# Output projection phase: earlier weight feed, later residual loads, PSUM bank order, and the second layer's residual affine moved to VectorE

A Trainium2 kernel in Tile, reviewed for correctness before it was run.

## The reference

~~~python
import math
import jax, jax.numpy as jnp
from jax import lax
import numpy as np
D_MODEL = 2048
BATCH = 1
SEQ = 128
DEPTH = 2
DEC_BATCH = 1
DEC_SEQ = 512
PAST_LEN = 128
GRID_W = 64
D_MIX = D_MODEL
ATT_HEADS = 8
ATT_KV_HEADS = 2
GQA_GROUP = ATT_HEADS // ATT_KV_HEADS
HEAD_DIM = 128
ATT_WIDTH = ATT_HEADS * HEAD_DIM
KV_WIDTH = ATT_KV_HEADS * HEAD_DIM
WINDOW = 128
ATT_BLOCK = 128
ROPE_BASE = 10000.0
HG_HEADS = 4
HG_DK = 128
HG_DV = 128
HG_KW = HG_HEADS * HG_DK
HG_WIDTH = HG_HEADS * HG_DV
HG_CHUNK = 32
GATE_EPS = 1e-6
CV_WIDTH = D_MIX - ATT_WIDTH - HG_WIDTH
CONV_TAPS = 31
SPLITS = (ATT_WIDTH, KV_WIDTH, KV_WIDTH, ATT_WIDTH,
          HG_KW, HG_WIDTH, HG_KW, HG_KW, HG_WIDTH,
          CV_WIDTH, CV_WIDTH, CV_WIDTH)
SPLIT_POINTS = tuple(int(s) for s in np.cumsum(SPLITS)[:-1])
D_IN = int(sum(SPLITS))
ALPHA = float((2 * DEPTH) ** 0.25)
BETA = float((8 * DEPTH) ** -0.25)
NEG = -1e30
kernel_name = "hymba_hgrn2_swa_conformer_dit_step"
F32 = jnp.float32
def layer_norm(x, w, b, eps=1e-5):
    xf = x.astype(F32)
    mu = jnp.mean(xf, axis=-1, keepdims=True)
    var = jnp.mean(jnp.square(xf - mu), axis=-1, keepdims=True)
    return ((xf - mu) * lax.rsqrt(var + eps) * w.astype(F32) + b.astype(F32)).astype(x.dtype)
def rms_norm(x, w, eps=1e-6):
    xf = x.astype(F32)
    return xf * lax.rsqrt(jnp.mean(xf * xf, axis=-1, keepdims=True) + eps) * w.astype(F32)
def axial_rope(x):
    seq_len = x.shape[1]
    rows = seq_len // GRID_W
    row = jnp.broadcast_to(jnp.arange(rows)[:, None], (rows, GRID_W)).reshape(-1)
    col = jnp.broadcast_to(jnp.arange(GRID_W)[None, :], (rows, GRID_W)).reshape(-1)
    half = HEAD_DIM // 2
    nf = half // 2
    inv = ROPE_BASE ** (-jnp.arange(nf, dtype=F32) / nf)
    def rot(xp, pos):
        ang = pos.astype(F32)[:, None] * inv[None, :]
        cos = jnp.cos(ang)[None, :, None, :]
        sin = jnp.sin(ang)[None, :, None, :]
        x1 = xp[..., :nf].astype(F32)
        x2 = xp[..., nf:].astype(F32)
        return jnp.concatenate([x1 * cos - x2 * sin, x2 * cos + x1 * sin], axis=-1)
    return jnp.concatenate([rot(x[..., :half], row), rot(x[..., half:], col)], axis=-1).astype(x.dtype)
def sink_softmax(logits, sink):
    s = jnp.broadcast_to(sink[:, :, None, None], logits.shape[:-1] + (1,))
    p = jax.nn.softmax(jnp.concatenate([logits, s], axis=-1), axis=-1)
    return p[..., :-1]
def context_attention(q, k, v, sink):
    B, L, H, D = q.shape
    nq = L // ATT_BLOCK
    scale = D ** -0.5
    qb = q.reshape(B, nq, ATT_BLOCK, ATT_KV_HEADS, GQA_GROUP, D).transpose(1, 0, 2, 3, 4, 5)
    def one_block(qblk):
        s = jnp.einsum('bqkgd,bckd->bkgqc', qblk, k).astype(F32) * scale
        p = sink_softmax(s, sink).astype(v.dtype)
        return jnp.einsum('bkgqc,bckd->bqkgd', p, v)
    o = lax.map(one_block, qb)
    return o.transpose(1, 0, 2, 3, 4, 5).reshape(B, L, H * D)
def latent_attention(q, k, v, ck, cv, sink):
    B, S, H, D = q.shape
    nb = S // ATT_BLOCK
    scale = D ** -0.5
    qb = q.reshape(B, nb, ATT_BLOCK, ATT_KV_HEADS, GQA_GROUP, D)
    pad = ((0, 0), (ATT_BLOCK, ATT_BLOCK), (0, 0), (0, 0))
    kb = jnp.pad(k, pad).reshape(B, nb + 2, ATT_BLOCK, ATT_KV_HEADS, D)
    vb = jnp.pad(v, pad).reshape(B, nb + 2, ATT_BLOCK, ATT_KV_HEADS, D)
    kl = jnp.concatenate([kb[:, :nb], kb[:, 1:nb + 1], kb[:, 2:]], axis=2)
    vl = jnp.concatenate([vb[:, :nb], vb[:, 1:nb + 1], vb[:, 2:]], axis=2)
    qpos = jnp.arange(S).reshape(nb, ATT_BLOCK)
    kpos = jnp.arange(nb)[:, None] * ATT_BLOCK - ATT_BLOCK + jnp.arange(3 * ATT_BLOCK)[None, :]
    mask = ((jnp.abs(qpos[:, :, None] - kpos[:, None, :]) <= WINDOW)
            & (kpos[:, None, :] >= 0) & (kpos[:, None, :] < S))
    s_loc = jnp.einsum('bnqkgd,bnrkd->bnkgqr', qb, kl).astype(F32) * scale
    s_loc = jnp.where(mask[None, :, None, None, :, :], s_loc, NEG)
    s_ctx = jnp.einsum('bnqkgd,bckd->bnkgqc', qb, ck.astype(q.dtype)).astype(F32) * scale
    p = sink_softmax(jnp.concatenate([s_loc, s_ctx], axis=-1), sink).astype(v.dtype)
    r = 3 * ATT_BLOCK
    o = (jnp.einsum('bnkgqr,bnrkd->bnqkgd', p[..., :r], vl)
         + jnp.einsum('bnkgqc,bckd->bnqkgd', p[..., r:], cv.astype(v.dtype)))
    return o.reshape(B, S, H * D)
def hgrn2_chunk_scan(q, k, v, logf, s0):
    B, L, H, DK = q.shape
    DV = v.shape[-1]
    n = L // HG_CHUNK
    def chunks(t):
        return t.reshape(B, n, HG_CHUNK, H, t.shape[-1]).transpose(1, 0, 3, 2, 4)
    causal = jnp.tril(jnp.ones((HG_CHUNK, HG_CHUNK), dtype=bool))
    def step(S, inp):
        qc, kc, vc, gc = inp
        G = jnp.cumsum(gc, axis=2)
        inter = jnp.einsum('bhtd,bhde->bhte', qc * jnp.exp(G), S)
        diff = jnp.where(causal[None, None, :, :, None],
                         G[:, :, :, None, :] - G[:, :, None, :, :], NEG)
        A = jnp.einsum('bhtd,bhtsd,bhsd->bhts', qc, jnp.exp(diff), kc)
        intra = jnp.einsum('bhts,bhse->bhte', A, vc)
        g_last = G[:, :, -1:, :]
        S_new = (jnp.exp(g_last[:, :, 0, :])[..., None] * S
                 + jnp.einsum('bhsd,bhse->bhde', kc * jnp.exp(g_last - G), vc))
        return S_new, inter + intra
    s_fin, o = lax.scan(step, s0.astype(F32), (chunks(q), chunks(k), chunks(v), chunks(logf)))
    o = o.transpose(1, 0, 3, 2, 4).reshape(B, L, H, DV)
    return o, s_fin
def hgrn2_branch(hq, hi, hf_f, hf_b, lb_f, lb_b, norm_w, s0_f, s0_b):
    B, L, _ = hq.shape
    q = jax.nn.silu(hq.astype(F32)).reshape(B, L, HG_HEADS, HG_DK) * (HG_DK ** -0.5)
    v = hi.astype(F32).reshape(B, L, HG_HEADS, HG_DV)
    def gates(hf, lb):
        lb = lb.astype(F32).reshape(HG_HEADS, HG_DK)
        one_minus_f = (1.0 - lb) * jax.nn.sigmoid(-hf.astype(F32).reshape(B, L, HG_HEADS, HG_DK))
        logf = jnp.log1p(-jnp.minimum(one_minus_f, 1.0 - GATE_EPS))
        return one_minus_f, logf
    k_f, g_f = gates(hf_f, lb_f)
    k_b, g_b = gates(hf_b, lb_b)
    o_f, s_f = hgrn2_chunk_scan(q, k_f, v, g_f, s0_f)
    o_b, s_b = hgrn2_chunk_scan(q[:, ::-1], k_b[:, ::-1], v[:, ::-1], g_b[:, ::-1], s0_b)
    o = o_f + o_b[:, ::-1]
    o = rms_norm(o, norm_w.reshape(HG_HEADS, HG_DV))
    return o.reshape(B, L, HG_WIDTH).astype(hq.dtype), jnp.stack([s_f, s_b], axis=1)
def conv_branch(ha, hb, w, b, ln_w, ln_b):
    u = ha * jax.nn.sigmoid(hb)
    y = lax.conv_general_dilated(u, w[:, None, :].astype(u.dtype), window_strides=(1,),
                                 padding=[(CONV_TAPS // 2, CONV_TAPS // 2)],
                                 dimension_numbers=('NWC', 'WIO', 'NWC'),
                                 feature_group_count=CV_WIDTH) + b.astype(u.dtype)
    return jax.nn.silu(layer_norm(y, ln_w, ln_b))
def modulation(cond, ada_w_l, ada_b_l):
    m = jax.nn.silu(cond) @ ada_w_l + ada_b_l
    return jnp.split(m, 3, axis=-1)
def trunk_layer(x, shift, scale, gate, w_in_l, w_out_l, ln_w_l, ln_b_l, sink_l, lb_l, hg_norm_l,
                conv_w_l, conv_b_l, conv_ln_w_l, conv_ln_b_l, ctx):
    B, L, _ = x.shape
    h = x * (1 + scale) + shift
    z = h @ w_in_l
    aq, ak, av, ag, hq, hi, hff, hfb, hgate, ca, cb, cgate = jnp.split(z, SPLIT_POINTS, axis=-1)
    q = aq.reshape(B, L, ATT_HEADS, HEAD_DIM)
    k = ak.reshape(B, L, ATT_KV_HEADS, HEAD_DIM)
    v = av.reshape(B, L, ATT_KV_HEADS, HEAD_DIM)
    sink = sink_l.astype(F32).reshape(ATT_KV_HEADS, GQA_GROUP)
    if ctx is None:
        att = context_attention(q, k, v, sink)
        s0 = jnp.zeros((B, 2, HG_HEADS, HG_DK, HG_DV), F32)
    else:
        ctx_k, ctx_v, s0 = ctx
        att = latent_attention(axial_rope(q), axial_rope(k), v, ctx_k, ctx_v, sink)
    hg_out, s_fin = hgrn2_branch(hq, hi, hff, hfb, lb_l[0], lb_l[1], hg_norm_l, s0[:, 0], s0[:, 1])
    cv_out = conv_branch(ca, cb, conv_w_l, conv_b_l, conv_ln_w_l, conv_ln_b_l)
    mix = jnp.concatenate([att * jax.nn.silu(ag), hg_out * jax.nn.silu(hgate),
                           cv_out * jax.nn.silu(cgate)], axis=-1)
    out = mix @ w_out_l
    x_new = layer_norm(ALPHA * x + gate * out, ln_w_l, ln_b_l)
    return x_new, k, v, s_fin.astype(x.dtype)
def setup_inputs(seed: int = 0) -> dict:
    key = jax.random.key(seed)
    ks = jax.random.split(key, 20)
    def nrm(k, shape, s):
        return s * jax.random.normal(k, shape, F32)
    col_scales = (1.0, 1.0, BETA, 1.0, 1.0, BETA, 1.0, 1.0, 1.0, BETA, 1.0, 1.0)
    col_scale = jnp.concatenate([jnp.full((n,), s, F32) for n, s in zip(SPLITS, col_scales)])
    return {
        "x_prompt": nrm(ks[0], (BATCH, SEQ, D_MODEL), 1.0),
        "x_sample": nrm(ks[1], (DEC_BATCH, DEC_SEQ, D_MODEL), 1.0),
        "cache_k": nrm(ks[2], (DEC_BATCH, DEPTH, PAST_LEN, ATT_KV_HEADS, HEAD_DIM), 1.0),
        "cache_v": nrm(ks[3], (DEC_BATCH, DEPTH, PAST_LEN, ATT_KV_HEADS, HEAD_DIM), 1.0),
        "state_hgrn": nrm(ks[4], (DEC_BATCH, DEPTH, 2, HG_HEADS, HG_DK, HG_DV), 0.5),
        "c": nrm(ks[5], (DEC_BATCH, D_MODEL), 1.0),
        "c_ctx": nrm(ks[6], (D_MODEL,), 1.0),
        "ada_w": nrm(ks[7], (DEPTH, D_MODEL, 3 * D_MODEL), 0.5 * D_MODEL ** -0.5),
        "ada_b": nrm(ks[8], (DEPTH, 3 * D_MODEL), 0.02),
        "w_in": nrm(ks[9], (DEPTH, D_MODEL, D_IN), D_MODEL ** -0.5) * col_scale,
        "w_out": nrm(ks[10], (DEPTH, D_MIX, D_MODEL), BETA * D_MIX ** -0.5),
        "attn_sink": nrm(ks[11], (DEPTH, ATT_HEADS), 0.5),
        "hg_lower_bounds": nrm(ks[12], (2, DEPTH, HG_KW), 0.5),
        "hg_norm_w": 1.0 + nrm(ks[13], (DEPTH, HG_WIDTH), 0.02),
        "conv_w": nrm(ks[14], (DEPTH, CONV_TAPS, CV_WIDTH), CONV_TAPS ** -0.5),
        "conv_b": nrm(ks[15], (DEPTH, CV_WIDTH), 0.02),
        "conv_ln_w": 1.0 + nrm(ks[16], (DEPTH, CV_WIDTH), 0.02),
        "conv_ln_b": nrm(ks[17], (DEPTH, CV_WIDTH), 0.02),
        "ln_w": 1.0 + nrm(ks[18], (DEPTH, D_MODEL), 0.02),
        "ln_b": nrm(ks[19], (DEPTH, D_MODEL), 0.02),
    }
def reference(x_prompt, x_sample, cache_k, cache_v, state_hgrn, c, c_ctx, ada_w, ada_b, w_in, w_out,
              attn_sink, hg_lower_bounds, hg_norm_w, conv_w, conv_b, conv_ln_w, conv_ln_b, ln_w, ln_b):
    lbs = jax.nn.softmax(hg_lower_bounds.astype(F32), axis=1)
    lbs = jnp.cumsum(lbs, axis=1) - lbs[:, :1]
    y_prompt = x_prompt
    ks_, vs_, ss_ = [], [], []
    for l in range(DEPTH):
        shift, scale, gate = modulation(c_ctx, ada_w[l], ada_b[l])
        y_prompt, k_l, v_l, s_l = trunk_layer(
            y_prompt, shift, scale, gate, w_in[l], w_out[l], ln_w[l], ln_b[l], attn_sink[l], lbs[:, l],
            hg_norm_w[l], conv_w[l], conv_b[l], conv_ln_w[l], conv_ln_b[l], None)
        ks_.append(k_l)
        vs_.append(v_l)
        ss_.append(s_l)
    new_cache_k = jnp.stack(ks_, axis=1)
    new_cache_v = jnp.stack(vs_, axis=1)
    new_state_hgrn = jnp.stack(ss_, axis=1)
    y_sample = x_sample
    for l in range(DEPTH):
        shift, scale, gate = modulation(c, ada_w[l], ada_b[l])
        y_sample, _, _, _ = trunk_layer(
            y_sample, shift[:, None, :], scale[:, None, :], gate[:, None, :], w_in[l], w_out[l],
            ln_w[l], ln_b[l], attn_sink[l], lbs[:, l], hg_norm_w[l], conv_w[l], conv_b[l],
            conv_ln_w[l], conv_ln_b[l], (cache_k[:, l], cache_v[:, l], state_hgrn[:, l]))
    return (y_prompt, y_sample, new_cache_k, new_cache_v, new_state_hgrn)
_drawn_inputs = setup_inputs
def setup_inputs(seed=0):
    import zlib
    import numpy as np
    out = dict(_drawn_inputs(seed))
    spreads = {}
    factors = {'cache_k': 8.0,
     'cache_v': 8.0,
     'state_hgrn': 8.0,
     'attn_sink': 64.0,
     'hg_norm_w': 53.177,
     'conv_b': 8.0,
     'conv_ln_w': 188.657,
     'conv_ln_b': 186.12}
    for name, (base, spread) in spreads.items():
        noise = np.random.default_rng([zlib.crc32(name.encode()), seed]).standard_normal(out[name].shape)
        drawn = base * np.exp(spread * noise) if base else spread * noise
        out[name] = __import__('jax').numpy.asarray(drawn.astype(out[name].dtype))
    for name, factor in factors.items():
        out[name] = (out[name] * factor).astype(out[name].dtype)
    return out
~~~

## The kernel before

This version passed the check below.

Parts that the change does not touch are left out, as marked.

~~~python
import numpy as np
from collections import deque
from contextlib import ExitStack
import concourse.bass as bass
import concourse.tile as tile
from concourse import mybir
from concourse._compat import with_exitstack
F32 = mybir.dt.float32
F32R = mybir.dt.float32r
BF16 = mybir.dt.bfloat16
U8 = mybir.dt.uint8
AF = mybir.ActivationFunctionType
ALU = mybir.AluOpType
AX = mybir.AxisListType
P = 128
D = 2048
KT = 16
T = 640
TT = 5
DEPTH = 2
ALPHA = float((2 * DEPTH) ** 0.25)
SC = 128.0 ** -0.5
CLAMP = 1.0 - 1e-6
NEG = -1e30
TAPS = 31
UW = 15 + 128 + 15 + 512 + 15
AW = 128 + 15 + 512
SLOT = 688
OFF = {"aq": 0, "ak": 1024, "av": 1280, "ag": 1536, "hq": 2560, "hi": 3072, "hff": 3584,
       "hfb": 4096, "hgate": 4608, "ca": 5120, "cb": 5632, "cgate": 6144}
NTILES = ([(n, j) for j in range(4) for n in ("hff", "hfb", "hi", "hq")]
# ... lines 32 to 36 left out
NN = len(NTILES)
LO0, LO1 = (0, 1, 2, 3), ()
RY = 2
NDV = 1408
W0 = 4
WN = (0, 3, 4)
CY = 5
RWO = 1.0
WKEEP = 3
FL = 3
HF = 3
WLA, WLH = 3, 3
LNA = 4
QY = 3
NPW = 3
# ... lines 52 to 54 left out
AY = 2
LNI = 2
LNP = ((1, 3), (1, 3), (), (), ())
GROUPS = [(0, 512), (512, 512), (1024, 512), (1536, 256), (1792, 256)]
SM = {}
# ... lines 60 to 64 left out
SMW = _o
ADAD = [(0, 2), (1, 1), (1, 0), (1, 2)]
RATE = ((1.0, 0.85, 0.5, 1.2), (0.5, 0.5, 0.0, 0.8))
BLOCK = object()
# ... lines 69 to 77 left out
class Slots(Free):
# ... lines 79 to 82 left out
    def take(self, dt=None):
        t, dt = self.f.popleft(), dt or self.dt
        if t not in self.cur or self.cur[t][0] != dt:
            ap = self.pool.tile([P, self.w], dt, name=t)
            self.cur[t] = (dt, ap)
            self.tag[ap.tensor.name] = t
        return self.cur[t][1]
    def get(self, dt=None):
        while not self.f:
            yield BLOCK
# ... lines 93 to 99 left out
def cap(ap, off, dims):
    return bass.AP(tensor=ap.tensor, offset=ap.offset + off, ap=[ap.ap[0]] + [list(d) for d in dims])
@with_exitstack
def trunk(ctx: ExitStack, tc: tile.TileContext, A: dict):
    nc = tc.nc
    act, dve, pool, pe, sync = nc.scalar, nc.vector, nc.gpsimd, nc.tensor, nc.sync
    sb = ctx.enter_context(tc.tile_pool(name="sb", bufs=1))
    psp = ctx.enter_context(tc.tile_pool(name="psp", bufs=1, space=bass.MemoryType.PSUM))
    drp = ctx.enter_context(tc.tile_pool(name="drp", bufs=1, space=bass.MemoryType.DRAM))
    ctx.enter_context(tc.manual_schedule())
    def new(name, shape, dt=F32):
        return sb.tile(shape, dt, name=name)
    HH = new("HH", [P, TT, KT, P], F32R)
    HL = new("HL", [P, TT, KT, P], F32R)
    RAW = Slots(sb, "raw", 8, 512)
    WH = Slots(sb, "wh", 16, 512, F32R)
    S = Slots(sb, "s", 9, SLOT)
# ... lines 117 to 135 left out
    ATS = [new(f"ats{i}", [P, 4]) for i in range(4)]
    bst = [new(f"bst{i}", [P, 8, 6]) for i in range(5)]
    mv = [new(f"mv{i}", [P, 4]) for i in range(2)]
    zt = [psp.tile([P, 1024], F32, name=f"z{i}") for i in range(2)]
    mb = [psp.tile([P, 512], F32, name=f"m{i}") for i in range(4)]
    ZP = Free(zt)
    M = Free(mb)
    crow = drp.tile([8, 2, 256], F32, name="crow")
    gsc = drp.tile([2, 2, D], F32, name="gsc")
    n0 = drp.tile([T, D], F32, name="n0")
    def region(name, side, tiles):
        p = tc.alloc_tile_pool(name=name, bufs=1, side=side, reuse_waits="tile")
        def make(n, w, dt=F32):
            return p.tile([P, w], dt, name=name + n)
        return p, make, {n: make(n, w) for n, w in tiles}
    SIDE = ("left", "right")
    HGT = (("kt", 2 * T), ("gg", 2 * T), ("q", T), ("v", T))
# ... lines 153 to 166 left out
    def close_layer(l):
        for p in (ar[l, 0], ar[l, 1], outs[l]):
            p[0].release()
    sync.dma_start(out=sm, in_=A["small"])
    sync.dma_start(out=ident, in_=A["ident"])
    pool.memset(scanm, 1.0)
    pool.tensor_copy(ones, scanm[:, 0:P])
    pool.memset(scanm[:, 0:T:128], 0.0)
    zd = {0: Zd.take()}
    pool.memset(zd[0], 0.0)
    pool.memset(eps5, 1e-5)
    pool.memset(eps6, 1e-6)
    scs = S.take()
    scond = scs[:, 0:512].rearrange("p (k c) -> p k c", c=32)
    pool.memset(scs[:, 0:512], 0.0)
    act.activation(scond[:, :, 0:2], sm[:, SM["cond"]:SM["cond"] + 32].rearrange("p (k c) -> p k c", c=2), AF.Silu)
    crs = S.take()
    sync.dma_start(out=crs[0:16, 0:256], in_=A["condr"])
    act.activation(crs[0:16, 0:256], crs[0:16, 0:256], AF.Silu)
    pool.dma_start(out=crow.rearrange("a c k -> (a c) k"), in_=crs[0:16, 0:256])
# ... lines 187 to 192 left out
    def load_consts():
        sync.dma_start(out=cos, in_=A["cos"])
        sync.dma_start(out=sin, in_=A["sin"])
        for t, n, w in ((amask, "amask", 640), (cmask, "cmask", 128)):
            s = S.take()
            sync.dma_start(out=s[:, 0:w], in_=A[n])
            dve.tensor_copy(t, s[:, 0:w])
            S.put(s)
    active = []
    flags = set()
    def wait(*fs):
        while not all(f in flags for f in fs):
            yield BLOCK
    adaq = deque()
    hold = set()
    KEEP = [0]
    credit = [0.0]
    def pump_ada():
        while adaq:
            try:
                return next(adaq[0]) is not BLOCK
            except StopIteration:
                adaq.popleft()
        return False
    def pump(n, rate=0.0):
        credit[0] += rate
        while credit[0] >= 1.0:
            credit[0] -= 1.0
            pump_ada()
# ... lines 222 to 232 left out
    def pump_until(cond):
        while not cond():
            if pump(1) == 0 and not pump_ada() and not cond():
                raise RuntimeError("blocked")
    def split(hi, lo, src, lo_eng=None, hi_eng=None):
        if hi_eng:
            hi_eng.tensor_copy(hi, src)
        else:
            act.copy(hi, src)
        (lo_eng or dve).tensor_tensor(lo, src, hi.bitcast(F32), op=ALU.subtract)
    def split_add(hi, lo, r):
        act.copy(hi, r)
# ... lines 245 to 249 left out
    def ada_pe(jobs, raws, after):
        tiles = [(jb, kq) for jb in jobs for kq in range(4)]
        fly = deque()
        nxt = 0
        for (part, nch), kq in tiles:
            while nxt < len(tiles) and raws:
                (p2, n2), k2 = tiles[nxt]
                r = raws.popleft()
                sync.dma_start(out=r, in_=A["adaw0"][p2, n2, k2])
                fly.append(r)
                nxt += 1
                if nxt == W0:
# ... lines 262 to 266 left out
            for g in range(4):
                pe.matmul(bank[32 * g:32 * g + 32, 0:256], lhsT=scond[:, 4 * kq + g, :],
                          rhs=r[:, 256 * g:256 * g + 256], start=(kq == 0), stop=(kq == 3))
            raws.append(r)
            if kq < 3:
                continue
            s = S.take()
            dve.tensor_copy(s[:, 0:256], bank[:, 0:256])
            M.put(bank)
# ... lines 276 to 280 left out
            dve.scalar_tensor_tensor(
                (shf, scl)[part][0][:, 2 * nch:2 * nch + 2, :], tmp, float(part),
                adab(0, part)[:, 2 * nch:2 * nch + 2].unsqueeze(2).to_broadcast([P, 2, 2]), op0=ALU.add, op1=ALU.add)
            M.put(b2)
            S.put(s)
            after(part, nch)
    def ada_dve(l, part):
        pi = ADAD.index((l, part))
        rows, fly = deque(), deque()
        tiles = [(kb, q) for kb in range(8) for q in range(8)]
        nrow = nxt = 0
        for kb, q in tiles:
            while nxt < len(tiles) and len(fly) < (HF if hold else FL):
                if fly and len(RAW.f) <= KEEP[0]:
                    break
                r = yield from RAW.get()
                sync.dma_start(out=r, in_=A["adawD"][pi, tiles[nxt][0], tiles[nxt][1]])
                fly.append(r)
                nxt += 1
            if nrow <= kb or (nrow <= min(kb + 1, 7) and q == 4):
                t = yield from S.get()
                sync.dma_start(out=t[:, 0:512], in_=crow[nrow].rearrange("c k -> (c k)").partition_broadcast(P))
                rows.append(t)
                nrow += 1
            yield
            r = fly.popleft()
            for n in range(2):
                if n:
                    yield
                for c in range(2):
                    o = 2 * (2 * q + n) + c
                    dve.scalar_tensor_tensor(junk, r[:, 256 * n:256 * n + 256], 1.0, rows[0][:, 256 * c:256 * c + 256],
                                             op0=ALU.mult, op1=ALU.mult, accum_out=aacc[:, kb, o:o + 1])
            RAW.put(r)
            if q == 7:
                S.put(rows.popleft())
        yield
        b = adab(l, part).unsqueeze(2).to_broadcast([P, KT, 2])
        t = yield from S.get()
        gT = t[:, 32:64].rearrange("p (c k) -> p c k", c=2)
# ... lines 321 to 324 left out
        if part == 2:
# ... lines 326 to 331 left out
            M.put(b2)
            act.dma_start(out=gsc[l].rearrange("c (k p) -> (c k) p", p=P), in_=t[0:32, 128:256])
        S.put(t)
        flags.add(("ada", l, part))
    xq = deque()
    def load_x0(k):
        s = S.take()
        act.dma_start(out=s[:, 0:T], in_=A["xT"][:, k, :])
        xq.append(s)
    def build_h0(k):
        s = xq.popleft()
# ... lines 343 to 360 left out
    CH = (slice(0, 384), slice(384, T))
    def psum_part(hi, lo):
        out = []
        for c in CH:
# ... lines 365 to 367 left out
            pe.matmul(b[:, 0:n], lhsT=ones, rhs=lo[:, c], start=False, stop=True)
            out.append((c, b[:, 0:n], b))
        return out
    HGS = Free([0, 1])
# ... lines 372 to 378 left out
    def e_hf(l, j, d, z):
# ... lines 380 to 393 left out
        if l > 0:
            dve.tensor_scalar(kd, kd, oml[:, d, j:j + 1], None, op0=ALU.mult)
        dve.tensor_scalar(u, kd, CLAMP, None, op0=ALU.min)
        act.activation(u, u, AF.Ln, bias=1.0, scale=-1.0)
        yield
# ... lines 399 to 436 left out
    def hg_main(l, j):
# ... lines 438 to 442 left out
        def get(n):
            out = []
            for _ in range(n):
                s = yield from S.get()
                out.append(s)
            return out
        def lev_exp(h, el, er):
# ... lines 450 to 463 left out
        def compact(bank, slot, L, R):
            for c in range(TT):
                for b in range(4):
                    o = 128 * c + 32 * b
                    pe.matmul(bank[32 * b:32 * b + 32, 160 * slot + 32 * c:160 * slot + 32 * c + 32],
                              lhsT=L[:, o:o + 32], rhs=R[:, o:o + 32], start=True, stop=True)
        def cpred(half, bank):
            dve.copy_predicated(
                zd[0][:, 320 * half:320 * half + 320].rearrange("p (a c b) -> p a c b", a=2, c=TT),
                cmask[:, 64 * half:64 * half + 64].rearrange("p (a b) -> p a b", a=2).unsqueeze(2)
                .to_broadcast([P, 2, TT, 32]),
                bank[:, 0:320].rearrange("p (a c b) -> p a c b", a=2, c=TT))
        e0, e1 = yield from get(2)
        lev_exp(64, e0, e1)
# ... lines 478 to 488 left out
        def dst(c):
            return bc[:, 0:128] if c == 0 else bl[:, 128 * (c - 1):128 * c]
        for c in range(TT):
            pe.matmul(dst(c), lhsT=e0[:, 128 * c:128 * c + 128], rhs=e1[:, 128 * c:128 * c + 128],
                      start=True, stop=True)
        for c in range(TT):
            for b in range(2):
                o = 128 * c + 64 * b
# ... lines 497 to 549 left out
        for b in range(4):
            r = slice(32 * b, 32 * b + 32)
            pool.tensor_copy(At[r, 0:T].rearrange("p (c x) -> p c x", c=TT)[:, :, r],
                             Cd[r, :].rearrange("p (c x) -> p c x", c=TT))
        S.put(cd)
        kf, kb = yield from get(2)
# ... lines 556 to 609 left out
        for c in range(4):
            o = bl[:, 128 * c:128 * c + 128]
            x = slice(128 * c, 128 * c + 128)
            y = slice(128 * c + 128, 128 * c + 256)
            pe.matmul(o, lhsT=v[:, y], rhs=At[:, y], start=True, stop=False)
            pe.matmul(o, lhsT=sf[:, x], rhs=qf[:, x], start=False, stop=False)
# ... lines 616 to 663 left out
    def e_ak(l, g, z):
# ... lines 665 to 678 left out
        else:
            yield from wait(("hgdone", l, 3))
            Zd.put(zd[0])
            kl = zd[0] = Zd.take(F32R)
        klo[l, g] = kl
        split(ar[l, g][2]["k"], kl[:, 0:T], s[:, 0:T])
# ... lines 685 to 688 left out
    def e_av(l, g, z):
# ... lines 690 to 696 left out
        V = ar[l, g][2]["v"]
# ... lines 698 to 732 left out
    def att(l):
        Pt, PT, ob = {}, {}, {}
        cs = kvres[l]
        PTF = []
        for _ in range(4):
            w = yield from WH.get()
            PTF.append(w)
        PF = []
        for i in range(AL2 + 1):
            w = yield from (WH if i < NPW else RAW).get(F32)
            PF.append(w)
        PW, PR = PF[:NPW], PF[NPW:]
        U = (1, 2, 3, 4, 0)
# ... lines 746 to 751 left out
        def width(u):
            return 128 if u == 0 else 128 * len(blocks(u - 1))
        def s1(h, u):
            g = h // 4
# ... lines 756 to 787 left out
            if u == 4:
                flags.add(("scored", l, h))
            if u == 4 and h >= 4:
                S.put(qlo.pop((l, h)))
            if u == 4 and h == 3:
                S.put(klo.pop((l, 0)))
        def s1b(h, u):
# ... lines 795 to 798 left out
            dve.reciprocal(ts[:, 3:4], ts[:, 1:2])
            dve.tensor_scalar(p[:, 0:w], p[:, 0:w], ts[:, 3:4], None, op0=ALU.mult)
        def s2(h, u):
            ps = [Pt.pop((h - 1, u)), Pt.pop((h, u))]
# ... lines 803 to 811 left out
            for x in range(0, n, 2):
# ... lines 813 to 819 left out
                split(hi[:, 0:256 * m], lo[:, 0:256 * m], b[:, 0:256 * m])
                out.append((hi, lo))
                M.put(b)
            PF.extend(ps)
            PT[h, u] = out
        def s3(h, u):
            g = h // 4
            if u == 0:
# ... lines 828 to 832 left out
                M.put(b)
                PF.append(cell)
                flags.add(("mix", l, h - 1))
                flags.add(("mix", l, h))
            else:
# ... lines 838 to 844 left out
                for y, x in enumerate(bl):
                    vh, vl = vblock(g, x)
                    ph, pl = (t[:, 256 * (y % 2):256 * (y % 2) + 256] for t in pt[y // 2])
                    for n_, (v_, p_) in enumerate(((vh, ph), (vh, pl), (vl, ph))):
                        pe.matmul(o, lhsT=v_, rhs=p_, start=(y == 0 and n_ == 0), stop=(y == len(bl) - 1 and n_ == 2))
                if i % 2:
                    if i == 1:
# ... lines 852 to 857 left out
                for t in pt:
                    PTF.extend(t)
                if u == 4 and h == 3:
                    S.put(vlo[l, 0])
        todo = deque((h + a, u) for h in range(0, 8, 2) for u in U for a in range(2))
        pipe = deque([None] * (AL3 + 1))
        while todo or any(pipe):
            nu = None
            if todo:
                h = todo[0][0] | 1
# ... lines 868 to 874 left out
            for d, z in ((AL3, False), (AL2 + 1, True)):
                if pipe[d] and pipe[d][0] % 2 and (pipe[d][1] == 0) == z:
                    yield from s3(*pipe[d])
            if pipe[AL2] and pipe[AL2][0] % 2:
                yield from s2(*pipe[AL2])
            if pipe[0]:
# ... lines 881 to 886 left out
        Zd.put(zd[0])
        zd[0] = Zd.take()
        pool.memset(zd[0], 0.0)
        WH.put(*PTF)
        RAW.put(*PR)
        WH.put(*PW)
        hold.discard(0)
        S.put(kvres[l], vlo[l, 1])
# ... lines 895 to 929 left out
    def conv_ln(l):
        yield from wait(*[("cacc", l, j) for j in range(4)], ("attdone", l))
        acc = [convs[l, j] for j in range(4)]
        segs = ((slice(0, 128), slice(0, 128)), (slice(128, T), slice(143, T + 15)))
        r = yield from S.get()
        r2 = yield from S.get()
# ... lines 936 to 964 left out
        yield
        total(((slice(0, T), slice(0, T)),))
        S.put(*acc, r2)
        for _ in range(CY):
# ... lines 969 to 1003 left out
    def w_load1(l, i, c):
        pump_until(lambda: RAW.f)
        r = RAW.take()
        sync.dma_start(out=r, in_=A["win"][l, i, c])
        wraw[l, i, c] = r
    def w_load(l, i):
        for c in range(4):
            w_load1(l, i, c)
    wsp = {}
    def w_split(l, i, c, lo_eng=None, hi_eng=None):
        pump_until(lambda: len(WH.f) >= 2)
        hi, lo = WH.take(), WH.take()
        r = wraw.pop((l, i, c))
        if lo_eng == "dma":
# ... lines 1018 to 1020 left out
        wsp[l, i, c] = (hi, lo)
        RAW.put(r)
    oraw = {}
    osp = {}
    OT = [(gi, q) for gi, (n0c, w) in enumerate(GROUPS) for q in range(KT * w // 512)]
    def o_load(l, t):
        pump_until(lambda: RAW.f)
        r = RAW.take()
        sync.dma_start(out=r, in_=A["wout"][l, t])
        oraw[l, t] = r
    def o_split(l, t):
        pump_until(lambda: len(WH.f) >= 2)
        hi, lo = WH.take(), WH.take()
        r = oraw.pop((l, t))
        split_add(hi, lo, r)
        osp[l, OT[t][0], OT[t][1]] = (hi, lo)
        RAW.put(r)
    def mm(l, i, z, ks, halves):
        za, zb = (z[0][:, 256:512], z[1][:, 0:384]) if isinstance(z, tuple) else (z[:, 256:512], z[:, 512:896])
        za = za.rearrange("p (a b) -> p a b", b=P)
        zb = zb.rearrange("p (a b) -> p a b", b=P)
        for k in ks:
# ... lines 1043 to 1045 left out
            for n_, (w_, h_) in enumerate(((wh, HH), (wh, HL), (wl, HH))):
                st_, sp_ = (k == 0 and n_ == 0), (k == KT - 1 and n_ == 2)
                if 0 in halves:
                    pe.matmul(za, lhsT=w_, rhs=h_[:, 0:2, k, :], start=st_, stop=sp_)
                if 1 in halves:
                    pe.matmul(zb, lhsT=w_, rhs=h_[:, 2:5, k, :], start=st_, stop=sp_)
    NS = 3
    zs = [zt[0], zt[1], (mb[2], mb[3])]
    M.f = deque(mb[0:2])
    ZP.f.clear()
    for k in range(6):
        load_x0(k)
    def start_mm(n):
        for i in range(NS):
            mm(0, i, zs[i], (2 * n, 2 * n + 1), (0, 1))
            if n % 2:
                WH.put(*wsp.pop((0, i, n // 2)))
    def after0(part, n):
        if part:
# ... lines 1065 to 1081 left out
    xp, _, xt = region("x", "left", [(str(i), 1024) for i in range(10)])
    ada_pe([(p, n) for n in range(8) for p in (1, 0)], deque(xt.values()), after0)
    xp.release()
    open_layer(0)
# ... lines 1086 to 1088 left out
    for l in range(DEPTH):
        if l == 0:
            adaq.extend([ada_dve(0, 2), ada_dve(1, 1), ada_dve(1, 0)])
        else:
            adaq.append(ada_dve(l, 2))
        active.append(ld_cache(l))
        def enqueue(i, z):
            name, j = NTILES[i]
            active.append(evac(l, name, j, z))
            if name == "hq":
                active.append(hg_main(l, j))
            if name == "aq" and j == 0:
                active.append(att(l))
            if name == "ca" and j == 3:
                active.append(conv_ln(l))
        first = NS if l == 0 else 2
        wnext = 4 * (first + 2)
        def ahead(i, c):
            nonlocal wnext
            m = 4 * (i + 1) + c
            if i + 1 < NN:
                w_split(l, i + 1, c, "dma")
            else:
                o_split(l, c)
            while wnext <= m + (WLH if 0 in hold else WLA):
                if wnext < 4 * NN:
                    w_load1(l, wnext // 4, wnext % 4)
                else:
                    o_load(l, wnext - 4 * NN)
                wnext += 1
        for i in range(first):
            enqueue(i, zs[i] if l == 0 else zt[i])
        for i in range(first, NN):
            pump_until(lambda: ZP.f)
            z = ZP.f.popleft()
            if i == HOLD0:
                hold.add(0)
            rate = RATE[l][0 if i < 20 else 1 if i < 32 else 2 if i < 45 else 3]
            for c in range(4):
                mm(l, i, z, (4 * c, 4 * c + 1), (0, 1))
                pump(3, rate)
                mm(l, i, z, (4 * c + 2, 4 * c + 3), (0, 1))
                WH.put(*wsp.pop((l, i, c)))
                ahead(i, c)
                pump(3, rate)
            enqueue(i, z)
        for k in range(KT):
            pump_until(lambda: ("gated", l, k) in flags)
            if k < 8 and k % 4 == 0:
                pump_until(lambda: all(("gated", l, k + i) in flags for i in range(4)))
                split(HH[:, 0, k:k + 4, :], HL[:, 0, k:k + 4, :],
                      ar[l, k // 4][2]["op"].rearrange("p (a b) -> p a b", b=P))
            t0 = 1 if k < 8 else 0
            split(HH[:, t0:, k, :], HL[:, t0:, k, :], mix[l, k].rearrange("p (a b) -> p a b", b=P))
        pump_until(lambda: not active)
        pump_until(lambda: ("ada", l, 2) in flags)
        close_layer(l)
        yp, _, yt = region(f"y{l}", "left", [("y", TT * D)])
        Y = yt["y"].rearrange("p (t n) -> p t n", t=TT)
        xsrc = A["xr"] if l == 0 else n0
        for tt in range(TT):
            pool.dma_start(out=Y[:, tt, :], in_=xsrc[128 * tt:128 * tt + 128, :])
        zh = [z[:, h:h + 512] for z in zt for h in (0, 512)]
        banks = deque(zh + mb)
        def rows(gi):
            n0c, w = GROUPS[gi]
            out = []
            for c in range(2):
                s = S.take()
                sync.dma_start(out=s[:, 0:w], in_=gsc[l, c, n0c:n0c + w].partition_broadcast(P))
                out.append(s)
            if l > 0:
                ab = []
                for nm in ("lnw_r", "lnb_r"):
                    s = S.take()
                    sync.dma_start(out=s[:, 0:w], in_=A[nm][l - 1, n0c:n0c + w].partition_broadcast(P))
                    ab.append(s)
                yv = Y[:, :, n0c:n0c + w]
                for s, op in zip(ab, (ALU.mult, ALU.add)):
                    pool.tensor_tensor(yv, yv, s[:, 0:w].unsqueeze(1).to_broadcast([P, TT, w]), op=op)
                S.put(*ab)
                if gi == 3:
                    pool.tensor_scalar(yv, yv, ALPHA, None, op0=ALU.mult)
            return out
        def y_gate(gi, tt, b, gb):
            w = GROUPS[gi][1]
            t = S.take()
            dve.tensor_tensor(t[:, 0:w], b[:, 0:w], gb[0 if tt == 0 else 1][:, 0:w], op=ALU.mult)
            return t
        def y_add(gi, tt, t):
            n0c, w = GROUPS[gi]
            y = Y[:, tt, n0c:n0c + w]
            if last and gi == 3:
                pool.tensor_tensor(y, y, t[:, 0:w], op=ALU.add)
            else:
                dve.scalar_tensor_tensor(y, y, ALPHA, t[:, 0:w], op0=ALU.mult, op1=ALU.add)
            for c in range(n0c // 256, (n0c + w) // 256):
                dve.bn_stats(bst[tt][:, c, :], Y[:, tt, 256 * c:256 * c + 256])
            S.put(t)
        last = l + 1 == DEPTH
        def affine_consts():
            lw = sm[:, SM["lnw"] + 16 * l:SM["lnw"] + 16 * l + 16].unsqueeze(2).to_broadcast([P, KT, 2])
            lbb = sm[:, SM["lnb"] + 16 * l:SM["lnb"] + 16 * l + 16].unsqueeze(2).to_broadcast([P, KT, 2])
            tmp = S.take()
            tv = tmp[:, 0:32].rearrange("p (k c) -> p k c", c=2)
            dve.tensor_tensor(tv, scl[l + 1], lbb, op=ALU.mult)
            dve.tensor_tensor(shf[l + 1], shf[l + 1], tv, op=ALU.add)
            dve.tensor_tensor(scl[l + 1], scl[l + 1], lw, op=ALU.mult)
            S.put(tmp)
        def ln_stat(tt):
            m_ = mv[tt % 2]
            dve.bn_aggr(m_[:, 0:2], bst[tt])
            act.activation(m_[:, 2:3], m_[:, 1:2], AF.Sqrt, bias=eps5)
            dve.reciprocal(m_[:, 3:4], m_[:, 2:3])
            return m_
        def ln_neg(tt, m_):
            nb = ATS[tt % 4]
            dve.scalar_tensor_tensor(nb[:, 0:1], m_[:, 0:1], -1.0, m_[:, 3:4], op0=ALU.mult, op1=ALU.mult)
            return nb
        def ln_norm(tt):
            m_ = ln_stat(tt)
            nb = ln_neg(tt, m_)
            y = Y[:, tt, 0:NDV]
            dve.tensor_scalar(y, y, m_[:, 0:1], m_[:, 3:4], op0=ALU.subtract, op1=ALU.mult)
            y = Y[:, tt, NDV:]
            act.activation(y, y, AF.Identity, bias=nb[:, 0:1], scale=m_[:, 3:4])
        def ln_next(tt):
            sync.dma_start(out=n0[128 * tt:128 * tt + 128, :], in_=Y[:, tt, :])
            c = 0 if tt == 0 else 1
            for q in range(4):
                b = banks.popleft()
                for i in range(4):
                    k = 4 * q + i
                    pe.transpose(b[:, 128 * i:128 * i + 128], Y[:, tt, 128 * k:128 * k + 128], ident)
                s = S.take()
                for i in range(4):
                    k = 4 * q + i
                    sc, sh = scl[l + 1][:, k, c:c + 1], shf[l + 1][:, k, c:c + 1]
                    x = slice(128 * i, 128 * i + 128)
                    if i < LNA:
                        act.activation(s[:, x], b[:, x], AF.Identity, bias=sh, scale=sc)
                    else:
                        dve.tensor_scalar(s[:, x], b[:, x], sc, sh, op0=ALU.mult, op1=ALU.add)
                banks.append(b)
                split(HH[:, tt, 4 * q:4 * q + 4, :].rearrange("p a b -> p (a b)"),
                      HL[:, tt, 4 * q:4 * q + 4, :].rearrange("p a b -> p (a b)"), s[:, 0:512],
                      pool if q in LNP[tt] else None, dve)
                S.put(s)
                yield
        def ln_out(tt):
            m_ = ln_stat(tt)
            dst = A["yp"] if tt == 0 else A["ys"][128 * (tt - 1):128 * tt, :]
            nb = ln_neg(tt, m_)
            nd = 2 if tt < TT - 1 else 3
            for q in (3, 0, 1, 2) if nd == 3 else (3, 0, 2, 1):
                y = Y[:, tt, 512 * q:512 * q + 512]
                if q >= nd:
                    act.activation(y, y, AF.Identity, bias=nb[:, 0:1], scale=m_[:, 3:4])
                    pool.tensor_tensor(y, y, fin[0][q], op=ALU.mult)
                    pool.tensor_tensor(y, y, fin[1][q], op=ALU.add)
                else:
                    dve.scalar_tensor_tensor(y, y, m_[:, 0:1], fin[0][q], op0=ALU.subtract, op1=ALU.mult)
                    dve.scalar_tensor_tensor(y, y, m_[:, 3:4], fin[1][q], op0=ALU.mult, op1=ALU.add)
                sync.dma_start(out=dst[:, 512 * q:512 * q + 512], in_=y)
        nload = wnext - 4 * NN
        nsplit = 4
        NO = len(OT)
        KEEP[0] = WKEEP
        def feed():
            nonlocal nload, nsplit
            while len(WH.f) >= 2 and nsplit < nload:
                o_split(l, nsplit)
                nsplit += 1
            while nload < NO and RAW.f and nload - nsplit < 5:
                o_load(l, nload)
                nload += 1
        feed()
        gnext = None
        for gi, (n0c, w) in enumerate(GROUPS[:-1]):
            gb = gnext or rows(gi)
            bs = [banks.popleft() for _ in range(TT)]
            kper = 512 // w
            for k0 in range(0, KT, 2):
                for tts, k in [(p, k) for p in ((range(3), range(3, TT)) if k0 == 0 else (range(TT),))
                               for k in (k0, k0 + 1)]:
                    hi, lo = osp[l, gi, k // kper]
                    o = w * (k % kper)
                    for tt in tts:
                        for n_, (h_, w_) in enumerate(((HH, hi), (HH, lo), (HL, hi))):
                            pe.matmul(bs[tt][:, 0:w], lhsT=h_[:, tt, k, :], rhs=w_[:, o:o + w],
                                      start=(k == 0 and n_ == 0), stop=(k == KT - 1 and n_ == 2))
                    if TT - 1 in tts:
                        if k % kper == kper - 1:
                            WH.put(*osp.pop((l, gi, k // kper)))
                            feed()
                        pump(1, RWO)
                if k0 == 8 and last:
                    gnext = rows(gi + 1)
            ts = [y_gate(gi, tt, bs[tt], gb) for tt in range(TT)]
            for tt in range(TT):
                y_add(gi, tt, ts[tt])
            banks.extend(bs)
            S.put(*gb)
        gi = len(GROUPS) - 1
        w = GROUPS[gi][1]
        gb = gnext or rows(gi)
        if last:
            cells = [RAW.take() for _ in range(8)]
            fin = [cells[0:4], cells[4:8]]
            for f, nm in zip(fin, ("lnw_r", "lnb_r")):
                for q in range(4):
                    sync.dma_start(out=f[q], in_=A[nm][l, 512 * q:512 * q + 512].partition_broadcast(P))
        else:
            pump_until(lambda: not adaq)
            affine_consts()
            w_load(l + 1, 0)
            w_load(l + 1, 1)
            obank = [mb[0], zh[1], zh[3], zh[1], zh[3]]
            banks = deque(mb[1:] + mb[:1])
        for tt in range(TT):
            b = banks.popleft() if last else obank[tt]
            for k in range(KT):
                hi, lo = osp[l, gi, k // 2]
                o = w * (k % 2)
                for n_, (h_, w_) in enumerate(((HH, hi), (HH, lo), (HL, hi))):
                    pe.matmul(b[:, 0:w], lhsT=h_[:, tt, k, :], rhs=w_[:, o:o + w],
                              start=(k == 0 and n_ == 0), stop=(k == KT - 1 and n_ == 2))
                if tt == TT - 1 and k % 2:
                    WH.put(*osp.pop((l, gi, k // 2)))
                    if not last and k < 8:
                        w_split(l + 1, 0, k // 2, pool if k // 2 in LO0 else None, pool)
            t = y_gate(gi, tt, b, gb)
            if last:
                banks.append(b)
            y_add(gi, tt, t)
            if last:
                ln_out(tt)
            else:
                g = ln_next(tt - 1) if tt > 0 else iter(())
                for _ in range(LNI):
                    next(g, None)
                ln_norm(tt)
                for _ in g:
                    pass
        S.put(*gb)
        if not last:
            mm(l + 1, 0, zt[0], range(KT), (0,))
            g = ln_next(TT - 1)
            for c in range(4):
                w_split(l + 1, 1, c, pool if c in LO1 else None, pool)
                next(g, None)
            next(g, None)
            yp.release()
            open_layer(l + 1)
            mm(l + 1, 1, zt[1], range(KT), (0,))
            w_load(l + 1, 2)
            w_load(l + 1, 3)
            for i in range(2):
                for c in range(4):
                    mm(l + 1, i, zt[i], range(4 * c, 4 * c + 4), (1,))
                    WH.put(*wsp.pop((l + 1, i, c)))
            for c in range(4):
                w_split(l + 1, 2, c, pool if c % 2 else None)
            ZP.f.clear()
            M.f = deque(mb)
            KEEP[0] = 0
        else:
            yp.release()
def pack(i):
# ... lines 1358 to 1364 left out
    cols = np.concatenate([np.arange(OFF[n] + 128 * j, OFF[n] + 128 * j + 128) for n, j in NTILES])
    w = w[:, :, cols].reshape(DEPTH, 4, 4, P, NN, P)
    a["win"] = ac(w.transpose(0, 4, 1, 3, 2, 5)).reshape(DEPTH, NN, 4, P, 512)
    wo = np.asarray(i["w_out"])
    tiles = []
    for n0c, wd in GROUPS:
        kper = 512 // wd
        t = wo[:, :, n0c:n0c + wd].reshape(DEPTH, KT // kper, kper, P, wd)
        tiles.append(t.transpose(0, 1, 3, 2, 4).reshape(DEPTH, KT // kper, P, 512))
    a["wout"] = ac(np.concatenate(tiles, 1))
    aw = np.asarray(i["ada_w"])
# ... lines 1376 to 1378 left out
    a["adawD"] = ac(ad.transpose(0, 1, 3, 5, 4, 2)).reshape(4, 8, 8, P, 512)
    a["lnw_r"] = ac(i["ln_w"])
    a["lnb_r"] = ac(i["ln_b"])
    a["ckT"] = ac(np.asarray(i["cache_k"])[0].transpose(0, 3, 2, 1)).reshape(DEPTH, P, 256)
    a["cv"] = ac(i["cache_v"][0]).reshape(DEPTH, P, 256)
# ... lines 1384 to 1407 left out
    inv = (np.float32(10000.0) ** (-np.arange(32, dtype=f) / np.float32(32))).astype(f)
    pos = np.where((p < 64)[:, None], (t // 64)[None], (t % 64)[None]).astype(f)
    ang = (pos * inv[p % 32][:, None]).astype(f)
    a["cos"] = np.cos(ang).astype(f)
    a["sin"] = (np.sin(ang) * np.where((p % 64) < 32, -1, 1)[:, None]).astype(f)
    m = np.zeros((P, 640), f)
    b = np.arange(P)
    m[:, 128:256] = np.where(b[None] >= p[:, None], 0, NEG)
    m[:, 384:512] = np.where(b[None] <= p[:, None], 0, NEG)
    a["amask"] = m
    si = (p % 32)[:, None]
    ti = np.arange(32)[None]
    same16, same8 = (si // 16 == ti // 16), (si // 8 == ti // 8)
    cm = np.stack([~same16, same16 & ~same8, same8 & (ti >= si), same8 & (ti <= si)], 1)
    a["cmask"] = cm.reshape(P, 128).astype(f)
    return a
OUTS = {"yp": (P, D), "ys": (512, D), "nk": (DEPTH, 2, P, P), "nv": (DEPTH, 2, P, P), "ns": (DEPTH, 2, 4, P, P)}
def kernel(**inputs):
# ... lines 1426 to 1429 left out
    A = {k: nc.dram_tensor(k, v.shape, mybir.dt.from_np(v.dtype), kind="ExternalInput").ap() for k, v in arrays.items()}
    for k, s in OUTS.items():
        A[k] = nc.dram_tensor(k, s, F32, kind="ExternalOutput").ap()
    with tile.TileContext(nc) as tc:
        trunk(tc, A)
    r = run_bass_kernel_spmd(nc, [arrays], core_ids=[0]).results[0]
    nk = np.ascontiguousarray(r["nk"].transpose(0, 3, 1, 2))[None]
    nv = np.ascontiguousarray(r["nv"].transpose(0, 2, 1, 3))[None]
    return (r["yp"].reshape(1, P, D), r["ys"].reshape(1, 512, D), nk, nv, r["ns"].reshape(1, DEPTH, 2, 4, P, P))
~~~

## The change

The change shortens the hand-over from the mixing phase to the output projection. Output-weight tiles are split while the mixed activations are still being split, and the first output group starts on the PSUM banks that come free earliest. The residual rows are loaded during the first group instead of before it. In the second layer the residual's LayerNorm weight and bias are fetched with the gate rows and applied on VectorE near the end of the preceding group (group 0's near the end of group 0 itself), so GpSimd no longer does that work.

~~~diff
--- before.py
+++ after.py
@@ -1131,58 +1131,70 @@
                 WH.put(*wsp.pop((l, i, c)))
                 ahead(i, c)
                 pump(3, rate)
             enqueue(i, z)
+        nload = wnext - 4 * NN
+        nsplit = 4
+        NO = len(OT)
+        KEEP[0] = WKEEP
+        def feed(deep=8):
+            nonlocal nload, nsplit
+            while len(WH.f) >= 2 and nsplit < nload and deep > 0:
+                o_split(l, nsplit)
+                nsplit += 1
+                deep -= 1
+            while nload < NO and RAW.f and nload - nsplit < 5:
+                o_load(l, nload)
+                nload += 1
         for k in range(KT):
             pump_until(lambda: ("gated", l, k) in flags)
             if k < 8 and k % 4 == 0:
                 pump_until(lambda: all(("gated", l, k + i) in flags for i in range(4)))
                 split(HH[:, 0, k:k + 4, :], HL[:, 0, k:k + 4, :],
                       ar[l, k // 4][2]["op"].rearrange("p (a b) -> p a b", b=P))
             t0 = 1 if k < 8 else 0
             split(HH[:, t0:, k, :], HL[:, t0:, k, :], mix[l, k].rearrange("p (a b) -> p a b", b=P))
+            if k >= 4 and k % 2:
+                pump(4)
+                feed(1)
         pump_until(lambda: not active)
         pump_until(lambda: ("ada", l, 2) in flags)
         close_layer(l)
         yp, _, yt = region(f"y{l}", "left", [("y", TT * D)])
         Y = yt["y"].rearrange("p (t n) -> p t n", t=TT)
         xsrc = A["xr"] if l == 0 else n0
-        for tt in range(TT):
+        def load_y(tt):
             pool.dma_start(out=Y[:, tt, :], in_=xsrc[128 * tt:128 * tt + 128, :])
         zh = [z[:, h:h + 512] for z in zt for h in (0, 512)]
-        banks = deque(zh + mb)
+        free = [t[:, h:h + 512] for t in zt if t.tensor.name != z.tensor.name for h in (0, 512)]
+        banks = deque(mb + free + [z[:, h:h + 512] for h in (0, 512)])
         def rows(gi):
             n0c, w = GROUPS[gi]
+            src = [gsc[l, c] for c in range(2)] + ([A["lnw_r"][l - 1], A["lnb_r"][l - 1]] if l else [])
             out = []
-            for c in range(2):
+            for r in src:
                 s = S.take()
-                sync.dma_start(out=s[:, 0:w], in_=gsc[l, c, n0c:n0c + w].partition_broadcast(P))
+                sync.dma_start(out=s[:, 0:w], in_=r[n0c:n0c + w].partition_broadcast(P))
                 out.append(s)
-            if l > 0:
-                ab = []
-                for nm in ("lnw_r", "lnb_r"):
-                    s = S.take()
-                    sync.dma_start(out=s[:, 0:w], in_=A[nm][l - 1, n0c:n0c + w].partition_broadcast(P))
-                    ab.append(s)
-                yv = Y[:, :, n0c:n0c + w]
-                for s, op in zip(ab, (ALU.mult, ALU.add)):
-                    pool.tensor_tensor(yv, yv, s[:, 0:w].unsqueeze(1).to_broadcast([P, TT, w]), op=op)
-                S.put(*ab)
-                if gi == 3:
-                    pool.tensor_scalar(yv, yv, ALPHA, None, op0=ALU.mult)
             return out
+        def affine(gi, gb):
+            n0c, w = GROUPS[gi]
+            for t in range(TT) if gi == 0 else (slice(0, TT),):
+                yv = Y[:, t, n0c:n0c + w]
+                for s, op in zip(gb[2:], (ALU.mult, ALU.add)):
+                    r = s[:, 0:w]
+                    dve.tensor_tensor(yv, yv, r if gi == 0 else r.unsqueeze(1).to_broadcast([P, TT, w]), op=op)
+            S.put(*gb[2:])
+            del gb[2:]
         def y_gate(gi, tt, b, gb):
             w = GROUPS[gi][1]
             t = S.take()
             dve.tensor_tensor(t[:, 0:w], b[:, 0:w], gb[0 if tt == 0 else 1][:, 0:w], op=ALU.mult)
             return t
         def y_add(gi, tt, t):
             n0c, w = GROUPS[gi]
             y = Y[:, tt, n0c:n0c + w]
-            if last and gi == 3:
-                pool.tensor_tensor(y, y, t[:, 0:w], op=ALU.add)
-            else:
-                dve.scalar_tensor_tensor(y, y, ALPHA, t[:, 0:w], op0=ALU.mult, op1=ALU.add)
+            dve.scalar_tensor_tensor(y, y, ALPHA, t[:, 0:w], op0=ALU.mult, op1=ALU.add)
             for c in range(n0c // 256, (n0c + w) // 256):
                 dve.bn_stats(bst[tt][:, c, :], Y[:, tt, 256 * c:256 * c + 256])
             S.put(t)
         last = l + 1 == DEPTH
@@ -1249,20 +1261,8 @@
                 else:
                     dve.scalar_tensor_tensor(y, y, m_[:, 0:1], fin[0][q], op0=ALU.subtract, op1=ALU.mult)
                     dve.scalar_tensor_tensor(y, y, m_[:, 3:4], fin[1][q], op0=ALU.mult, op1=ALU.add)
                 sync.dma_start(out=dst[:, 512 * q:512 * q + 512], in_=y)
-        nload = wnext - 4 * NN
-        nsplit = 4
-        NO = len(OT)
-        KEEP[0] = WKEEP
-        def feed():
-            nonlocal nload, nsplit
-            while len(WH.f) >= 2 and nsplit < nload:
-                o_split(l, nsplit)
-                nsplit += 1
-            while nload < NO and RAW.f and nload - nsplit < 5:
-                o_load(l, nload)
-                nload += 1
         feed()
         gnext = None
         for gi, (n0c, w) in enumerate(GROUPS[:-1]):
             gb = gnext or rows(gi)
@@ -1281,10 +1281,16 @@
                         if k % kper == kper - 1:
                             WH.put(*osp.pop((l, gi, k // kper)))
                             feed()
                         pump(1, RWO)
+                if gi == 0 and k0 in (2, 4, 6, 8, 10):
+                    load_y(k0 // 2 - 1)
                 if k0 == 8 and last:
                     gnext = rows(gi + 1)
+                if k0 == 12 and last:
+                    if gi == 0:
+                        affine(gi, gb)
+                    affine(gi + 1, gnext)
             ts = [y_gate(gi, tt, bs[tt], gb) for tt in range(TT)]
             for tt in range(TT):
                 y_add(gi, tt, ts[tt])
             banks.extend(bs)
~~~

## The check

The check is the build for the chip, then a run in the instruction-level simulator with its race detector on. The run must end, and the outputs must be finite and agree with the reference within bounds. The ways it can end:

A. it passes
B. a data race: two accesses to the same memory (SBUF, PSUM or DRAM) that nothing orders, a PSUM bank conflict among them
C. a semaphore race: a wait that different increments can meet, or an increment or clear that is not ordered with a wait and can change what the wait sees
D. deadlock or hang: instructions wait on each other for ever, whether the build finds the cycle, the simulator stops, or the run times out
E. NaN or inf turns up in an output or on the way
F. wrong values: finite, but they differ from the reference by more than the check allows
G. a read of memory that was never written or still holds another tile's data, or an access out of bounds
H. the build refuses the kernel: no space, an operand or instruction that the hardware rules do not allow, or a check of the builder such as low-precision accumulation
I. the chip stops the program with an error

## The review, before the run

**S slots (9).** This is the tightest count.
- In layer 1, `rows(0)` now holds 4 slots, and `gnext = rows(gi + 1)` at `k0 == 8` brings that to 8.
- At `k0 == 12`, `affine(0, gb)` and `affine(1, gnext)` each return 2 and `del gb[2:]` trims the lists, which leaves 4. The five `y_gate` takes then reach exactly 9, the same peak as before.
- Later groups go 2 + 4 = 6, then 4, then 9.
- In layer 0, gate rows 2 + `y_gate` 5 + at most 2 `ada_dve` rows make 9, unchanged. By then layer 1's only ada job has finished and returned its slot.

**WH (16).**
- At the end of the projection loop, output tiles 0 to 3 hold 8. While `att` lives it holds 4 + `NPW` = 7, so only 1 is free and `feed(1)` skips its split.
- After `att` ends, four early splits fill all 16. No visible code needs WH again before the group loop, and each pop there frees a pair for `feed()`.
- `deep=8` never limits the default call, because 16 slots hold 8 pairs.
- Groups 0 to 3 pop 56 tiles. With 8 split ahead, all 64 are split before group 4, so the eight `RAW.take()` calls for `fin` still succeed.

**RAW (8).** The loop ends with `wnext = 4*NN + 7`, so `nload` is 7 and `nsplit` is 4. Loads ahead are capped at 5, and `feed` takes a slot only when one is free. `ada_dve` with `KEEP` at 3 stops prefetching once it has one tile in flight and at most 3 RAW slots are free. The earlier `KEEP[0] = WKEEP` can slow ada but not starve it. `att` took its RAW cells at its start, and the wait at `k == 4` needs all of heads 4 to 7 gated before the first `feed(1)`.

**Y.** `load_y(k0 // 2 - 1)` at `k0` 2, 4, 6, 8 and 10 covers `tt` 0 to 4. The first reader is `affine(0, …)` at `k0 == 12`, or `y_add` after the group in layer 0. Nothing reads Y before it is written. All five writes still go out on the GpSimd queue in the same order, so the first one carries the wait on the released layer region as before. `n0` and `gsc` are pool tiles in DRAM, so their writers stay ordered ahead of these reads.

**Affine coverage.** Group 0 is handled explicitly. Groups 1 to 4 are handled by `affine(gi + 1, gnext)` from `gi` 0 to 3, once each and before their `y_add`. The group 3 special case lost its `ALPHA` prescale and its plain add together, so `ALPHA` is applied exactly once. For groups 1 to 4, in-place fp32 `tensor_tensor` with the broadcast operand keeps the old shapes.

**PSUM.** `banks` is `mb` (4), the halves of the z tile not last used (2), then the halves of `z` (2): eight distinct banks. `z` is the last tile popped from `ZP`; the `zh` comprehension does not rebind it. Each group accumulates five outputs in five different banks. This respects the bank-wide clearing by a first matmul described in the Trainium skill, "PSUM — Partial Sum Buffer". `pump_until(lambda: not active)` precedes any reuse, and Tile orders PE writes against the `y_gate` reads. Ada parts 0 and 1 show no M use, so ada does not collide with `banks`. The final group's `obank` handling is unchanged.

**Indices.** `gsc[l, c]` and `A["lnw_r"][l - 1]` give 1-D views, and the slice and broadcast match the old expressions.

**Engine order.** The schedule is manual and every dependency points backwards in program order. VectorE waiting on the Y loads cannot close a cycle.

**Least trust.** The early `feed(1)` and `pump(4)` run while generators are still active, so an unseen RAW or WH user in the gating or `conv_ln` code could block. Even then, at most 5 RAW slots are held by the feed and ada keeps releasing its own. A second, smaller doubt is `z.tensor.name`, which would fail if a tuple ever entered `ZP`.

Chances: A 87%, B 2%, C 1%, D 3%, E 1%, F 2%, G 1%, H 2%, I 1%.
Forecast: A.

## The result

The version passed the check. It also gave the right result on a Trainium2 chip.

## An earlier try

An earlier version of this change read memory that it had not written, or went out of bounds:

~~~text
RuntimeError: Attempt to read data for sbuf tensor y1y_19721 (id: 225) accessed memory that's potentially conflicting with
  - y0y_9491 (line 149, id: 155)
  - o1h0_11476 (line 149, id: 157)
  - o1h3_11479 (line 149, id: 160)
  - a10op_13963 (line 149, 
~~~

From that version to this one:

~~~diff
--- before.py
+++ after.py
@@ -1163,48 +1163,43 @@
         Y = yt["y"].rearrange("p (t n) -> p t n", t=TT)
         xsrc = A["xr"] if l == 0 else n0
         def load_y(tt):
             pool.dma_start(out=Y[:, tt, :], in_=xsrc[128 * tt:128 * tt + 128, :])
         zh = [z[:, h:h + 512] for z in zt for h in (0, 512)]
         free = [t[:, h:h + 512] for t in zt if t.tensor.name != z.tensor.name for h in (0, 512)]
         banks = deque(mb + free + [z[:, h:h + 512] for h in (0, 512)])
         def rows(gi):
             n0c, w = GROUPS[gi]
+            src = [gsc[l, c] for c in range(2)] + ([A["lnw_r"][l - 1], A["lnb_r"][l - 1]] if l else [])
             out = []
-            for c in range(2):
+            for r in src:
                 s = S.take()
-                sync.dma_start(out=s[:, 0:w], in_=gsc[l, c, n0c:n0c + w].partition_broadcast(P))
+                sync.dma_start(out=s[:, 0:w], in_=r[n0c:n0c + w].partition_broadcast(P))
                 out.append(s)
-            if l > 0:
-                ab = []
-                for nm in ("lnw_r", "lnb_r"):
-                    s = S.take()
-                    sync.dma_start(out=s[:, 0:w], in_=A[nm][l - 1, n0c:n0c + w].partition_broadcast(P))
-                    ab.append(s)
-                yv = Y[:, :, n0c:n0c + w]
-                for s, op in zip(ab, (ALU.mult, ALU.add)):
-                    pool.tensor_tensor(yv, yv, s[:, 0:w].unsqueeze(1).to_broadcast([P, TT, w]), op=op)
-                S.put(*ab)
-                if gi == 3:
-                    pool.tensor_scalar(yv, yv, ALPHA, None, op0=ALU.mult)
             return out
+        def affine(gi, gb):
+            n0c, w = GROUPS[gi]
+            for t in range(TT) if gi == 0 else (slice(0, TT),):
+                yv = Y[:, t, n0c:n0c + w]
+                for s, op in zip(gb[2:], (ALU.mult, ALU.add)):
+                    r = s[:, 0:w]
+                    dve.tensor_tensor(yv, yv, r if gi == 0 else r.unsqueeze(1).to_broadcast([P, TT, w]), op=op)
+            S.put(*gb[2:])
+            del gb[2:]
         def y_gate(gi, tt, b, gb):
             w = GROUPS[gi][1]
             t = S.take()
             dve.tensor_tensor(t[:, 0:w], b[:, 0:w], gb[0 if tt == 0 else 1][:, 0:w], op=ALU.mult)
             return t
         def y_add(gi, tt, t):
             n0c, w = GROUPS[gi]
             y = Y[:, tt, n0c:n0c + w]
-            if last and gi == 3:
-                pool.tensor_tensor(y, y, t[:, 0:w], op=ALU.add)
-            else:
-                dve.scalar_tensor_tensor(y, y, ALPHA, t[:, 0:w], op0=ALU.mult, op1=ALU.add)
+            dve.scalar_tensor_tensor(y, y, ALPHA, t[:, 0:w], op0=ALU.mult, op1=ALU.add)
             for c in range(n0c // 256, (n0c + w) // 256):
                 dve.bn_stats(bst[tt][:, c, :], Y[:, tt, 256 * c:256 * c + 256])
             S.put(t)
         last = l + 1 == DEPTH
         def affine_consts():
             lw = sm[:, SM["lnw"] + 16 * l:SM["lnw"] + 16 * l + 16].unsqueeze(2).to_broadcast([P, KT, 2])
             lbb = sm[:, SM["lnb"] + 16 * l:SM["lnb"] + 16 * l + 16].unsqueeze(2).to_broadcast([P, KT, 2])
             tmp = S.take()
             tv = tmp[:, 0:32].rearrange("p (k c) -> p k c", c=2)
@@ -1281,22 +1276,26 @@
                     for tt in tts:
                         for n_, (h_, w_) in enumerate(((HH, hi), (HH, lo), (HL, hi))):
                             pe.matmul(bs[tt][:, 0:w], lhsT=h_[:, tt, k, :], rhs=w_[:, o:o + w],
                                       start=(k == 0 and n_ == 0), stop=(k == KT - 1 and n_ == 2))
                     if TT - 1 in tts:
                         if k % kper == kper - 1:
                             WH.put(*osp.pop((l, gi, k // kper)))
                             feed()
                         pump(1, RWO)
-                if gi == 0 and k0 in (4, 6, 8, 10, 12):
-                    load_y(k0 // 2 - 2)
+                if gi == 0 and k0 in (2, 4, 6, 8, 10):
+                    load_y(k0 // 2 - 1)
                 if k0 == 8 and last:
                     gnext = rows(gi + 1)
+                if k0 == 12 and last:
+                    if gi == 0:
+                        affine(gi, gb)
+                    affine(gi + 1, gnext)
             ts = [y_gate(gi, tt, bs[tt], gb) for tt in range(TT)]
             for tt in range(TT):
                 y_add(gi, tt, ts[tt])
             banks.extend(bs)
             S.put(*gb)
         gi = len(GROUPS) - 1
         w = GROUPS[gi][1]
         gb = gnext or rows(gi)
         if last:
~~~

## Which parts matter

Each of these was run through the same check:

- the change without its part at lines 1143 to 1143 (from `pump_until(lambda: not active)`) of the kernel before: passed the check

## Why

**What the change depends on.** The residual rows Y used to be loaded before group 0. Now `load_y` runs inside group 0, so every reader of Y has to come later in the code than the load of the row it reads. The earlier try decides this point.

**The earlier try.** There `rows` still held the layer-1 affine, `pool.tensor_tensor(yv, yv, ...)` over `Y[:, :, n0c:n0c + w]`. `gb = gnext or rows(gi)` calls `rows(0)` before group 0's first matmul, while the first load came only at `k0 == 4`. The instruction therefore read Y while its bytes still belonged to earlier tiles.

The message fits. It names a read of `y1y_19721` and lists `y0y_9491`, `o1h0_11476` and others as earlier owners. It names `y1` and not `y0` because `rows` touched Y only `if l > 0`. The printed text does not name the instruction, so that step is read from the code. `rows(1)` at `k0 == 8` would also have been too early, because only loads 0, 1 and 2 had been issued by then.

**What orders Y now.** `rows` only fetches rows into S slots. `load_y(k0 // 2 - 1)` covers `tt` 0 to 4 at `k0` 2, 4, 6, 8 and 10. The first readers are `affine(gi, gb)` and `affine(gi + 1, gnext)` at `k0 == 12`. In layer 0 the first reader is `y_add`, after the group. Each reader follows its writer in code, so Tile has a write to wait on. Moving the loads one trip earlier is not what repairs the order: a load at `k0 == 12` would still stand above the affine call in that trip (not run).

**S slots, 9 in all.** In layer 1, group 0's four rows and four more at `k0 == 8` make 8. The two `affine` calls each return 2, which leaves 4, and five `y_gate` tiles bring it to exactly 9.
- With `affine` placed after the `ts = [...]` line, the second `y_gate` would find S empty and `popleft` would fail (not run).
- Without `del gb[2:]`, the closing `S.put(*gb)` would return two slots twice, and one buffer could then go to two holders (not run; the body of `put` is left out).

**Arithmetic.** Group 0 gets its affine directly, and groups 1 to 4 get it from the preceding group, once each. Group 3 lost its prescale by `ALPHA` and its plain add together, so `y_add` applies `ALPHA` once for every group. Keeping only one half of that pair would have given wrong values (not run). The extra rows are fetched when `l` is nonzero and consumed when `last` holds. The two agree because `DEPTH` is 2.

**PSUM.** `banks` still holds eight distinct banks: the four in `mb`, two halves of the other z tile, and two halves of `z`. Groups 0 to 3, and layer 1's final group, give their five outputs five different banks. Layer 0's final group uses `obank`, which the change leaves as it was and which names `zh[1]` and `zh[3]` twice. In groups 0 to 3 all `y_gate` reads come before `banks.extend(bs)`. `pump_until(lambda: not active)` and the wait for `("ada", l, 2)` come before the first reuse.

**Early weight feed.** The run without the part at line 1143 passed. By the line numbers that part is the block with `pump(4)` and `feed(1)`. It is therefore not needed for a right result, and the version with it passed too. `deep > 0` limits each early call to one split, and `len(WH.f) >= 2` makes it skip that split when it lacks room.

**What is not settled.** The other parts were not run separately. No timing is shown, so whether any part saves time is open. In the runs shown, moving the affine from GpSimd to VectorE was tried only together with its new position.

## On a chip

This version also gave the right result on a Trainium2 chip, so that is not left open here. In general a simulator pass does not show how engine streams overlap on silicon, where two engines in one PSUM bank and quadrant can lose writes or return wrong data instead of stalling; that rests on the Trainium skill, "PSUM — Partial Sum Buffer". Nothing shown gives the speed on the chip.

## The review in hindsight

The forecast was right. The step that decided it is "The first reader is `affine(0, …)` at `k0 == 12`, or `y_add` after the group in layer 0", set against loads at `k0` 2 to 10. That is exactly where the earlier try broke, with the affine still inside `rows` and so ahead of the loads. The S count of 8, then 4, then 9 and the pairing of `ALPHA` with the group 3 add also hold by the code.

One real flaw is in the PSUM paragraph: "Each group accumulates five outputs in five different banks" does not hold for layer 0's final group, where `obank` names two banks twice. That code is unchanged, so the forecast did not suffer. The choice of least trust is open to argument. The review named the early `feed(1)` and `pump(4)`. `feed(1)` skips a split or a load when slots are short, but the slots it does take stay held, so the doubt was a fair one. The passing run shows that no unseen user blocked on them, and the run without them shows that the result does not need them. The tighter margin in the printed code lay in the order of the Y loads against `affine` and in the S peak that uses all nine slots. Both were checked correctly but not ranked first.

## What to carry to other kernels

When a load is moved later, list every reader of the buffer in code order, including reads hidden in helpers whose names suggest they only fetch something. Splitting such a helper into a fetch and an apply step, and placing the apply step after the last load, is, by the code, what put the reads after the loads in the passing version. Check each layer or branch separately: the earlier helper read the buffer only when `l > 0`, and the reported tile belonged to the second layer.
